# A change to a kernel

A Trainium2 kernel in raw Bass. Each change is traced through the code before it is run; then its result is given, and at the end why.

## The inputs

From the reference program:

~~~python
D_MODEL = 2048
BATCH = 1
SEQ = 256
DEPTH = 2
CHUNK = 64
Q_BLOCK = 128
MLA_HEADS = 8
Q_LORA = 512
KV_LORA = 256
NOPE_DIM = 128
ROPE_DIM = 64
QK_HEAD = NOPE_DIM + ROPE_DIM
MLA_V_DIM = 128
MLA_WIDTH = MLA_HEADS * MLA_V_DIM
ROPE_BASE = 10000.0
GLA_HEADS = 4
GLA_DK = 128
GLA_DV = 256
GLA_K_WIDTH = GLA_HEADS * GLA_DK
GLA_WIDTH = GLA_HEADS * GLA_DV
GATE_RANK = 16
GATE_TAU = 16.0
MIX_WIDTH = MLA_WIDTH + GLA_WIDTH
IN_SPLITS = (Q_LORA, KV_LORA, ROPE_DIM, GLA_K_WIDTH, GLA_K_WIDTH, GLA_WIDTH, GATE_RANK, GLA_WIDTH)
IN_DIM = sum(IN_SPLITS)
D_FF = 5632
CONV_W = 3
NORM_EPS = 1e-6
kernel_name = "hybrid_mla_gla_convffn_trunk"
_drawn_inputs = setup_inputs
def setup_inputs(seed: int = 0) -> dict:
    key = jax.random.key(seed)
    ks = jax.random.split(key, 24)
    L = DEPTH
    def nrm(k, shape, fan_in):
        return jax.random.normal(k, shape, jnp.float32) * (fan_in ** -0.5)
    def gain(k, shape):
        return 1.0 + 0.02 * jax.random.normal(k, shape, jnp.float32)
    x = jax.random.normal(ks[0], (BATCH, SEQ, D_MODEL), jnp.float32)
    positions = jnp.broadcast_to(jnp.arange(SEQ, dtype=jnp.int32), (BATCH, SEQ))
    return {
        "x": x,
        "positions": positions,
        "attn_norm": gain(ks[1], (L, D_MODEL)),
        "w_in": nrm(ks[2], (L, D_MODEL, IN_DIM), D_MODEL),
        "cq_norm": gain(ks[3], (L, Q_LORA)),
        "w_uq": nrm(ks[4], (L, Q_LORA, MLA_HEADS * QK_HEAD), Q_LORA),
        "ckv_norm": gain(ks[5], (L, KV_LORA)),
        "w_ukv": nrm(ks[6], (L, KV_LORA, MLA_HEADS * (NOPE_DIM + MLA_V_DIM)), KV_LORA),
        "q_norm": gain(ks[7], (L, QK_HEAD)),
        "k_norm": gain(ks[8], (L, QK_HEAD)),
        "w_gate": nrm(ks[9], (L, GATE_RANK, GLA_K_WIDTH), GATE_RANK),
        "b_gate": 0.1 * jax.random.normal(ks[10], (L, GLA_K_WIDTH), jnp.float32),
        "gla_out_norm": gain(ks[11], (L, GLA_DV)),
        "mla_out_norm": gain(ks[12], (L, MLA_WIDTH)),
        "w_out": nrm(ks[13], (L, MIX_WIDTH, D_MODEL), MIX_WIDTH),
        "ffn_norm": gain(ks[14], (L, D_MODEL)),
        "w_up": nrm(ks[15], (L, D_MODEL, 2 * D_FF), D_MODEL),
        "conv_w": nrm(ks[16], (L, CONV_W, 2 * D_FF), CONV_W),
        "conv_b": 0.02 * jax.random.normal(ks[17], (L, 2 * D_FF), jnp.float32),
        "w_down": nrm(ks[18], (L, D_FF, D_MODEL), D_FF),
    }
def setup_inputs(seed=0):
    import zlib
    import numpy as np
    out = dict(_drawn_inputs(seed))
    spreads = {}
    factors = {'cq_norm': 4.569,
     'q_norm': 4.064,
     'k_norm': 4.696,
     'gla_out_norm': 5.676,
     'mla_out_norm': 3.046,
     'ffn_norm': 3.231,
     'conv_b': 3.091}
    for name, (base, spread) in spreads.items():
        noise = np.random.default_rng([zlib.crc32(name.encode()), seed]).standard_normal(out[name].shape)
        drawn = base * np.exp(spread * noise) if base else spread * noise
        out[name] = __import__('jax').numpy.asarray(drawn.astype(out[name].dtype))
    for name, factor in factors.items():
        out[name] = (out[name] * factor).astype(out[name].dtype)
    return out
~~~

## The kernel

This version passes the check below. Parts that the changes do not touch are left out, as marked.

~~~python
from contextlib import ExitStack
import numpy as np
import concourse.bass as bass
from concourse import mybir
F32 = mybir.dt.float32
F32R = mybir.dt.float32r
I32 = mybir.dt.int32
ACT = mybir.ActivationFunctionType
ALU = mybir.AluOpType
AX_X = mybir.AxisListType.X
P = 128
T = 256
TT = T // P
D = 2048
KT = D // P
DEPTH = 2
# ... lines 17 to 19 left out
QK = NOPE + ROPE
GH, GDK, GDV, RANK, TAU, CHUNK = 4, 128, 256, 16, 16.0, 64
GK_W, GV_W = GH * GDK, GH * GDV
C_CQ, C_CKV = 0, Q_LORA
C_KR = C_CKV + KV_LORA
C_GQ = C_KR + ROPE
C_GK = C_GQ + GK_W
C_GV = C_GK + GK_W
# ... lines 28 to 33 left out
CONV = 3
SLOTS = 3
WORDS = 2048
K_TOK = [0, 6, 10]
K_MISC = 4
K_FEAT = K_TOK[2] + 4
K_UKV = K_FEAT + 18
K_UQ = K_UKV + HEADS // 4
# ... lines 42 to 55 left out
assert DEPTH == 2
# ... lines 57 to 62 left out
ROW_LOADS = 11 + 3 * DEPTH
TWO_PI = 6.283185307179586
TURN_PARTS = (6.28125, 0.0019350051879882812, 3.01991598196686e-07)
NEARLY_PI = 3.1415925
ROUNDER = 12582912.0
ROPE_BASE = 10000.0
G_ATTN, G_FFN, G_CQ, G_CKV, G_MLA, G_GLA, G_QN, G_QR, G_KN, G_KR = 0, 16, 32, 36, 38, 46, 48, 49, 50, 51
GAINS = 52
FT2 = 2 * FT
PARAMS = GAINS + (CONV + 1) * FT2
CO_ID, CO_ONES, CO_SUF, CO_ROT, CO_IND, CO_FREQ, CO_EPS, CO_EPSQ, CO_ONE_HOT = 0, P, 2 * P, 3 * P, 4 * P, 4 * P + 2, 4 * P + 3, 4 * P + 4, 4 * P + 5
CONSTS = 4 * P + 8
class Signal:
    def __init__(self, sem, n):
        self.sem, self.n = sem, n
    def at(self, turn, count):
        return turn * self.n + count
def trunk_program(nc, t, out):
    with ExitStack() as ctx:
        def sb(name, shape, dt=F32):
            return ctx.enter_context(nc.sbuf_tensor(name, shape, dt))
        def semaphore(name):
            return ctx.enter_context(nc.semaphore(name))
        def signal(name, n):
            return Signal(semaphore(name), n)
        raw = sb("raw", [P, SLOTS, WORDS])
        hi = sb("hi", [P, SLOTS, WORDS], F32R)
        lo = sb("lo", [P, SLOTS, WORDS], F32R)
        xT = sb("xT", [P, KT, T])
        hx = sb("hx", [P, KT, 2 * T], F32R)
        mid = sb("mid", [P, 2 * GROUP, 2 * T], F32R)
        z = sb("z", [P, 18, T])
        zm = sb("zm", [P, T])
        qkn = sb("qkn", [P, 16, T])
        gv = sb("gv", [P, TT, GV_W])
        v = sb("v", [P, TT, HEADS * VD])
        half = sb("half", [P, 2, 2, T])
        sq = sb("sq", [P, 2, 2, T])
        gains = sb("gains", [P, GAINS])
        conv_p = sb("conv_p", [P, CONV + 1, 2, GROUP])
        params_all = sb("params_all", [P, DEPTH, PARAMS])
        cst = sb("cst", [P, CONSTS])
# ... lines 105 to 110 stand in the diff
        rows = gv[:, :, :].rearrange("p a b -> p (a b)")
        gk = qkn[:, 8:12, :].rearrange("p a b -> p (a b)").rearrange("p (t c) -> p t c", t=TT)
        la = qkn[:, 12:16, :].rearrange("p a b -> p (a b)").rearrange("p (t c) -> p t c", t=TT)
        state = v[:, 0, :].rearrange("p (h e) -> p h e", h=GH)
        oT = qkn[:, 0:8, :].rearrange("p (e h) t -> p e (h t)", e=2)
        qn = gv[:, :, :].rearrange("p a b -> p (a b)").rearrange("p (h t) -> p h t", t=T)
# ... lines 117 to 130 left out
        ubuf = [x[:, 0:2 * (T + CONV - 1)].rearrange("p (a t) -> p a t", a=2) for x in (vflat[:, 1024:2048], qkn_flat)]
        conv_all = params_all[:, :, GAINS:PARAMS].rearrange("p l (j s f) -> p l j s f", j=CONV + 1, s=2)
        ident = cst[:, CO_ID:CO_ID + P]
        ones = cst[:, CO_ONES:CO_ONES + P]
        to_column = [cst[:, CO_ONE_HOT + 1 - i:CO_ONE_HOT + 3 - i] for i in range(2)]
        suf = cst[:, CO_SUF:CO_SUF + P]
        rot = cst[:, CO_ROT:CO_ROT + P]
        ind = cst[:, CO_IND:CO_IND + 2]
        freq = cst[:, CO_FREQ:CO_FREQ + 1]
        eps = cst[:, CO_EPS:CO_EPS + 1]
        eps_q = cst[:, CO_EPSQ:CO_EPSQ + 1]
# ... lines 142 to 149 left out
        G = ctx.enter_context(nc.psum_tensor("G", [P, 4, 512], F32))
        X = ctx.enter_context(nc.psum_tensor("X", [P, 4, 512], F32))
        def h_slot(which, tile):
            return (tile + 8 * which) % KT
        def turn_of(j):
            return (j + 4) % 8
        def normed_at(j):
            order = [4, 5, 6, 0, 7, 1, 2, 3]
            return sum(3 if i >= 4 else 1 for i in order[:order.index(j) + 1])
# ... lines 159 to 165 stand in the diff
        def out_bank(n):
            return G[:, n % 4, :] if n < 6 else X[:, n % 4, :]
        def bank2(u):
            if u >= U_FFN and (u - U_FFN) % 4 >= 2:
                return X[:, 2 * (u % 2):2 * (u % 2) + 2, :]
            return G[:, 2 * (u % 2):2 * (u % 2) + 2, :]
        def head_parts(buf, k):
            rows = buf[:, k % SLOTS, 0:4 * 2 * QK].rearrange("p (a c) -> p a c", a=4)
            as_loaded = rows.rearrange("p a (h c) -> p a h c", h=2)
            for a, b in ((0, NOPE), (NOPE, QK)):
                used = rows[:, :, 2 * a:2 * b].rearrange("p a (h c) -> p a h c", h=2)
                yield used, as_loaded[:, :, :, a:b]
        raw_landed = [semaphore(f"raw_landed{s}") for s in range(SLOTS)]
        hi_ready = semaphore("hi_ready")
        lo_ready = semaphore("lo_ready")
        slot_free = semaphore("slot_free")
        unit_done = semaphore("unit_done")
        unit_free = semaphore("unit_free")
        half_copied = semaphore("half_copied")
# ... lines 185 to 191 stand in the diff
        x_turned = semaphore("x_turned")
        x_copied = semaphore("x_copied")
        out_turned = semaphore("out_turned")
        out_copied = [semaphore(f"out_copied{i}") for i in range(2)]
        out_stored = semaphore("out_stored")
        params_set = signal("params_set", 1)
        gate_landed = signal("gate_landed", 32)
        misc_landed = [signal(f"misc_landed{i}", 16) for i in range(2)]
        in_squared = signal("in_squared", 8)
        in_square_used = signal("in_square_used", 6)
# ... lines 202 to 270 left out
        x_added = semaphore("x_added")
# ... lines 272 to 283 left out
        w_in = t["w_in"].rearrange("l (k p) n -> l p k n", p=P)
# ... lines 285 to 302 left out
        def _(sp):
            def load(r, k, shape, src, at_start=False):
                n = shape[0] * shape[1]
                dst = raw[:, k % SLOTS, 0:n].rearrange("p (a b) -> p a b", a=shape[0])
                sp.wait_ge(lo_ready, r * SLOTS + k + 1)
# ... lines 308 to 320 stand in the diff
                sp.dma_start(rows[at:at + n, 0:DEPTH * P].rearrange("a (l b) -> a l b", l=DEPTH),
                             src.rearrange("l (a b) -> a l b", b=P)).then_inc(rows_landed, 16)
            for l in range(DEPTH):
                row(l, G_ATTN, 16, t["attn_norm"][(l + 1) % DEPTH].rearrange("(a b) -> a b", b=P))
            both_rows(G_FFN, 16, t["ffn_norm"])
# ... lines 326 to 329 left out
            for col, name in ((G_QN, "q_norm"), (G_KN, "k_norm")):
                both_rows(col, 1, t[name][:, 0:NOPE])
                for i in range(2):
                    sp.dma_start(rows[col + 1:col + 2, 0:DEPTH * P].rearrange("a (l b) -> a l b", l=DEPTH)[:, :, i * ROPE:(i + 1) * ROPE],
                                 t[name][:, NOPE:QK].rearrange("l (a b) -> a l b", b=ROPE)).then_inc(rows_landed, 16)
            for l in range(DEPTH):
                at = (DEPTH + l * (CONV + 1)) * P
                sp.dma_start(rows[0:FT2, at:at + CONV * P].rearrange("a (j b) -> a j b", j=CONV),
                             t["conv_w"][l].rearrange("j (a b) -> a j b", b=P)).then_inc(rows_landed, 16)
                sp.dma_start(rows[0:FT2, at + CONV * P:at + (CONV + 1) * P],
                             t["conv_b"][l].rearrange("(a b) -> a b", b=P)).then_inc(rows_landed, 16)
            def up(l, g, par, r, k, ur, u):
                for f in range(2):
                    for side in range(2):
                        for h in range(2):
                            load(r, k + 4 * f + 2 * side + h, (8, 256),
                                 w_up[bass.ds(l, 1), :, 8 * h:8 * h + 8,
                                      bass.ds(g * (GROUP * P) + (f * 256 + side * D_FF), 256)])
            def down(l, g, par, r, k, ur, u):
# ... lines 349 to 362 stand in the diff
                    sp.wait_ge(lo_ready, r * SLOTS + k + 1)
                    for a, b, c0 in ((0, ROPE, C_KR), (ROPE, ROPE + RANK, C_A)):
                        src = w_in[L, :, 8 * h:8 * h + 8, c0:c0 + b - a].rearrange("o p k n -> p (o k) n")
                        if a == 0:
                            sp.dma_start(dst[:, :, a:b], src).then_inc(raw_landed[k % SLOTS], 16)
                        else:
                            sp.dma_start(dst[:, :, a:b], src).then_inc(misc_landed[h].sem, 16)
                tokens_block(1)
                tokens_block(2)
                for i, c0 in enumerate(FEAT_COLS):
                    for h in range(2):
                        load(r, K_FEAT + 2 * i + h, (8, 256), w_in[L, :, 8 * h:8 * h + 8, c0:c0 + 256], c0 + h == 0)
                for j in range(2):
                    load(r, K_UKV + j, (2, 1024), w_ukv[L, :, :, 1024 * j:1024 * j + 1024])
                for j in range(4):
                    load(r, K_UQ + j, (4, 384), w_uq[L, :, :, 384 * j:384 * j + 384])
                for h in (1, 0):
                    for i in range(8):
                        load(r, K_OUT + 8 * (1 - h) + i, (8, 256), w_out[L, :, 8 * h:8 * h + 8, 256 * i:256 * i + 256],
                             i + h == 0)
                mlp_order(sp, l, up, down)
                first_chunks(r, CHUNKS, DEPTH - 1)
            for n in range(8):
                g, i = n // 2, n % 2
                if n < OUT_BY_ACT:
                    sp.wait_ge(out_copied[0], n + 1)
                else:
                    sp.wait_ge(out_copied[1], n + 1 - OUT_BY_ACT)
                sp.dma_start(out[0, i * P:(i + 1) * P, 512 * g:512 * g + 512], out_tok(n)).then_inc(out_stored, 16)
            sp.wait_ge(out_stored, 16 * 8)
        @block.gpsimd
        def _(pool):
# ... lines 395 to 401 left out
            sum_squares(in_squared, in_square_used, 0)
            for l in range(DEPTH):
# ... lines 404 to 411 left out
                def o_round_off(h):
                    m = 8 + 2 * h
                    pool.wait_ge(o_high.sem, o_high.at(l, h + 1))
                    pool.tensor_tensor(hx[:, m:m + 2, T:2 * T], oT[:, :, h * T:(h + 1) * T],
                                       hx[:, m:m + 2, 0:T].bitcast(F32), ALU.subtract).then_inc(o_ready.sem, 1)
# ... lines 417 to 429 left out
                sum_squares(in_squared, in_square_used, l + 1)
        @block.scalar
        def _(act):
# ... lines 433 to 437 left out
            def split(r, k, l=None):
                n = WORDS
                if k in (K_MISC, K_MISC + 1):
                    n = 640
                    act.wait_ge(misc_landed[k - K_MISC].sem, misc_landed[k - K_MISC].at(l, 16))
                act.wait_ge(raw_landed[k % SLOTS], (r + k // SLOTS + 1) * 16)
                act.wait_ge(slot_free, r * SLOTS + k + 1)
                if K_UQ <= k < K_OUT:
                    for (_, part), (dst, _) in zip(head_parts(raw, k), head_parts(hi, k)):
                        ins = act.activation(dst, part, ACT.Copy)
                    ins.then_inc(hi_ready, 1)
                else:
                    act.activation(hi[:, k % SLOTS, 0:n], raw[:, k % SLOTS, 0:n], ACT.Copy).then_inc(hi_ready, 1)
            def copy_half(u, banks=2):
                act.activation(half[:, u % 2, 0:banks, :], bank2(u)[:, 0:banks, T:2 * T],
                               ACT.Copy).then_inc(half_copied, 1)
            def square_x(squared, used, turn, i):
                if i >= 2:
                    act.wait_ge(used.sem, used.at(turn, i - 1))
                act.activation(sq[:, i % 2, :, :], xT[:, 2 * i:2 * i + 2, :], ACT.Square).then_inc(squared.sem, 1)
# ... lines 458 to 462 left out
            def round_x(which, i, gain_at):
                for j in range(2):
                    tile = 2 * i + j
                    act.activation(hx[:, h_slot(which, tile), 0:T], xT[:, tile, :], ACT.Copy,
                                   scale=gain_at[:, tile:tile + 1]).then_inc(h_high.sem, 1)
            def mid_round(l, g, par, f):
                act.wait_ge(product_done.sem, product_done.at(l * NG + g, f + 1))
                m = GROUP * par + 2 * f
                act.activation(mid[:, m:m + 2, 0:T], yu, ACT.Copy).then_inc(mid_high.sem, 1)
            def up(l, g, par, r, k, ur, u):
                turn = l * NG + g
                for s in range(8):
                    split(r, k + s + 2)
# ... lines 476 to 483 left out
                    if s % 2:
                        act.wait_ge(slot_free, r * SLOTS + (k + s + 1 + SLOTS))
# ... lines 486 to 489 left out
            def down(l, g, par, r, k, ur, u):
                for q in range(4):
                    split(r, k + q + 2)
                    if q == 1 and k + 4 < CHUNKS:
                        mid_round(l, g + 1, 1 - par, 1)
                    if k + 4 == CHUNKS:
                        for i in ((), (0, 1), (2, 3), (4, 5, 6, 7))[q]:
# ... lines 497 to 516 stand in the diff
                    act.wait_ge(unit_done, l * MID_UNITS + 4 + j + 1)
                    copy_half(U_UQ + 2 * j)
                    split(r, K_UQ + j + 2)
                    act.wait_ge(slot_free, r * SLOTS + K_UQ + j + 1 + SLOTS)
                    copy_half(U_UQ + 2 * j + 1, 1)
                def copy_ukv(j):
                    for i in range(2):
                        act.wait_ge(unit_done, l * MID_UNITS + 2 * j + i + 1)
                        copy_half(U_UKV + 3 * j + i)
                        if i == 0:
                            split(r, K_UKV + j + 2)
# ... lines 528 to 533 left out
                def o_round(h):
                    act.wait_ge(o_gated.sem, o_gated.at(l, h + 1))
                    act.activation(hx[:, 8 + 2 * h:10 + 2 * h, 0:T], oT[:, :, h * T:(h + 1) * T], ACT.Copy).then_inc(o_high.sem, 1)
# ... lines 537 to 539 left out
                    if turn_of(j) >= 1:
                        act.wait_ge(qk_summed.sem, qk_summed.at(l, turn_of(j)))
                    heads = qn[:, 2 * j:2 * j + 2, :] if j < 4 else kn[:, 2 * j - 8:2 * j - 6, :]
                    act.activation(sq[:, 0, :, :], heads, ACT.Square).then_inc(qk_squared.sem, 1)
                    act.activation(sq[:, 1, 0, :], qkr[:, j, :], ACT.Square).then_inc(qk_squared.sem, 1)
                def qk_mean_root(j):
# ... lines 546 to 552 stand in the diff
                    split(r, k + 2)
                act.wait_ge(slot_free, r * SLOTS + K_MISC + 2 + SLOTS)
                act.activation(rs[0:80, 0:T], X[0:80, 1, T:2 * T], ACT.Copy).then_inc(misc_half.sem, 1)
                for q in range(4):
                    split(r, K_TOK[1] + q + 2)
                act.wait_ge(gate_logits.sem, gate_logits.at(l, 1))
                act.activation(la, X[:, 2:4, :], ACT.Abs).then_inc(gate_soft.sem, 1)
                split(r, K_TOK[2] + 2)
                act.wait_ge(gate_soft.sem, gate_soft.at(l, 1))
                act.activation(la, la, ACT.Exp, scale=-1.0).then_inc(gate_soft.sem, 1)
                split(r, K_TOK[2] + 3)
                act.wait_ge(gate_soft.sem, gate_soft.at(l, 2))
                act.activation(la, la, ACT.Ln, bias=ones[:, 0:1]).then_inc(gate_soft.sem, 1)
                for q in range(2, 4):
                    split(r, K_TOK[2] + q + 2)
# ... lines 568 to 572 left out
                for i in range(9):
                    split(r, K_FEAT + 2 * i + 2)
                    split(r, K_FEAT + 2 * i + 3)
                    act.wait_ge(slot_free, r * SLOTS + K_FEAT + 2 * i + 2 + SLOTS)
# ... lines 577 to 591 left out
                    if i == 6:
                        for n in range(3):
                            act.wait_ge(c_scaled.sem, c_scaled.at(l, 2 * n + 2))
                            act.activation(mid[:, 2 * n:2 * n + 2, 0:T], z[:, Z_CQ + 2 * n:Z_CQ + 2 * n + 2, :], ACT.Copy).then_inc(c_high.sem, 1)
# ... lines 596 to 598 left out
                    if i == 7:
# ... lines 600 to 604 left out
                        for i in range(2):
                            act.activation(qkr[64 * i:64 * i + 64, 4:8, :],
                                           zm[0:64, :].rearrange("p (o t) -> p o t", o=1).to_broadcast([64, 4, T]),
                                           ACT.Copy).then_inc(kr_spread.sem, 1)
# ... lines 609 to 626 left out
                for j in range(4):
# ... lines 628 to 630 left out
                    split(r, K_OUT + j + 2)
                def exps(h):
# ... lines 633 to 635 left out
                    for b in range(TT):
# ... lines 637 to 642 left out
                split(r, K_OUT + 6)
                for h in range(HEADS):
# ... lines 645 to 649 left out
                    act.activation(probT[:, h % 2, 0:3 * P], X[:, 2, 0:3 * P], ACT.Copy).then_inc(probs_copied.sem, 1)
                    if h in (1, 3, 5):
                        split(r, K_OUT + 7 + h // 2)
# ... lines 653 to 658 left out
                for i in range(4):
                    act.wait_ge(a_scaled.sem, a_scaled.at(l, 2 * i + 2))
                    act.activation(hx[:, 2 * i:2 * i + 2, 0:T], qn[:, 2 * i:2 * i + 2, :], ACT.Copy).then_inc(a_high.sem, 1)
# ... lines 662 to 670 left out
                act.wait_ge(slot_free, r * SLOTS + K_FFN + SLOTS)
# ... lines 672 to 676 left out
            for n in range(OUT_BY_ACT):
                act.wait_ge(out_turned, n + 1)
                act.activation(out_tok(n), out_bank(n), ACT.Copy).then_inc(out_copied[0], 1)
        @block.vector
        def _(dve):
            def split(r, k):
                n = 640 if k in (K_MISC, K_MISC + 1) else WORDS
                s = k % SLOTS
                dve.wait_ge(hi_ready, r * SLOTS + k + 1)
                if K_UQ <= k < K_OUT:
                    for (_, part), (h, _), (dst, _) in zip(head_parts(raw, k), head_parts(hi, k), head_parts(lo, k)):
                        ins = dve.tensor_tensor(dst, part, h.bitcast(F32), ALU.subtract)
                    ins.then_inc(lo_ready, 1)
                else:
                    dve.tensor_tensor(lo[:, s, 0:n], raw[:, s, 0:n], hi[:, s, 0:n].bitcast(F32),
                                      ALU.subtract).then_inc(lo_ready, 1)
            def add_halves(u, dst, banks=2):
                dve.tensor_tensor(dst, bank2(u)[:, 0:banks, 0:T], half[:, u % 2, 0:banks, :],
# ... lines 695 to 706 left out
            def round_off_x(turn, which, i, gain_at):
                dve.wait_ge(h_high.sem, h_high.at(turn, 16 * which + 2 * i + 2))
                for j in range(2):
                    tile = 2 * i + j
                    h = hx[:, h_slot(which, tile), :]
                    dve.scalar_tensor_tensor(h[:, T:2 * T], xT[:, tile, :], gain_at[:, tile:tile + 1],
                                             h[:, 0:T].bitcast(F32), ALU.mult, ALU.subtract).then_inc(h_ready.sem, 1)
# ... lines 714 to 720 left out
            def mid_round_off(l, g, par, f):
                m = GROUP * par + 2 * f
                dve.wait_ge(mid_high.sem, mid_high.at(l * NG + g, f + 1))
                dve.tensor_tensor(mid[:, m:m + 2, T:2 * T], yu, mid[:, m:m + 2, 0:T].bitcast(F32),
                                  ALU.subtract).then_inc(mid_ready.sem, 1)
            def up(l, g, par, r, k, ur, u):
# ... lines 727 to 731 left out
                for s in range(8):
                    split(r, k + s + 2)
# ... lines 734 to 737 left out
                    if s % 2 == 0:
                        continue
# ... lines 740 to 749 left out
                    add_halves(un, ub[:, :, CONV - 1:CONV - 1 + T])
# ... lines 751 to 754 left out
                    dve.tensor_tensor(*scaled(ub[:, :, CONV - 1:CONV - 1 + T])).then_inc(conv_step.sem, 1)
                    for n, j in enumerate((2, 1, 0)):
                        dve.wait_ge(conv_step.sem, conv_step.at(turn, step + 2 * n + 1))
                        for i in range(2):
                            tap = conv_p[:, j, side, 2 * f + i:2 * f + i + 1]
                            if n == 0:
                                dve.tensor_scalar(y[:, i, :], ub[:, i, j:j + T], tap,
                                                  conv_p[:, CONV, side, 2 * f + i:2 * f + i + 1],
# ... lines 763 to 769 left out
            def down(l, g, par, r, k, ur, u):
                for q in range(4):
                    if k + q + 2 <= CHUNKS:
                        split(r, k + q + 2)
# ... lines 774 to 777 left out
                    for i in range(2):
                        if i == 0:
                            dve.wait_ge(unit_done, l * MID_UNITS + g * 4 + (8 + q + 1))
                        else:
                            dve.wait_ge(slot_free, r * SLOTS + (k + q + 1 + SLOTS))
                        add_to_x(l, u + 2 * q + i, g * 8 + (16 + 2 * q + i), 4 * q + 2 * i)
                    if k + q + 2 > CHUNKS:
                        split(r, k + q + 2)
                    if k + 4 == CHUNKS and q >= 1:
                        round_off_x(l + 1, 0, 2 * q - 2, gains[:, G_ATTN:G_ATTN + KT])
                        round_off_x(l + 1, 0, 2 * q - 1, gains[:, G_ATTN:G_ATTN + KT])
                if k + 4 == CHUNKS:
                    round_off_x(l + 1, 0, 6, gains[:, G_ATTN:G_ATTN + KT])
                    round_off_x(l + 1, 0, 7, gains[:, G_ATTN:G_ATTN + KT])
            dve.sem_inc(lo_ready, SLOTS)
            dve.sem_inc(unit_free, 2)
            dve.memset(zm[64:96, :], 1.0).then_inc(zeroed, 1)
            dve.wait_ge(zeroed, 1)
# ... lines 796 to 825 stand in the diff
                            dve.scalar_tensor_tensor(la, X[:, 2:4, :], 0.0, la, ALU.min, ALU.subtract).then_inc(gate_log.sem, 1)
                    dve.wait_ge(slot_free, r * SLOTS + K_TOK[j] + 4 + SLOTS)
                    if j == 0:
                        norm_scale_x(l, 0)
                    dst = gk if j == 0 else gv[:, :, 512 * (j - 1):512 * j]
                    for b in range(TT):
                        ins = dve.tensor_scalar(dst[:, b, :], bank2(U_TOK + j)[:, b, :], x_scale_rows[:, b:b + 1], None, ALU.mult)
# ... lines 833 to 859 left out
                for s in range(2):
                    split(r, K_MISC + s + 2)
# ... lines 862 to 875 left out
                dve.tensor_scalar(rs[:, T:2 * T], rs[:, T:2 * T], ROUNDER, None, ALU.subtract).then_inc(angle_step.sem, 1)
                for i, part in enumerate(TURN_PARTS):
                    dve.wait_ge(angle_step.sem, angle_step.at(l, 4 + i))
                    dve.scalar_tensor_tensor(sin[:, :], rs[:, T:2 * T], -part, sin[:, :], ALU.mult, ALU.add).then_inc(angle_step.sem, 1)
# ... lines 880 to 887 left out
                for i in range(9):
                    split(r, K_FEAT + 2 * i + 2)
                    split(r, K_FEAT + 2 * i + 3)
# ... lines 891 to 906 left out
                    if i == 6:
                        for n in range(3):
                            dve.wait_ge(c_high.sem, c_high.at(l, n + 1))
                            dve.tensor_tensor(mid[:, 2 * n:2 * n + 2, T:2 * T], z[:, Z_CQ + 2 * n:Z_CQ + 2 * n + 2, :],
                                              mid[:, 2 * n:2 * n + 2, 0:T].bitcast(F32), ALU.subtract).then_inc(c_ready.sem, 1)
# ... lines 912 to 915 left out
                def uq_out(j):
                    dve.wait_ge(half_copied, l * HALF_COPIES + H_UQ + 2 * j + 1)
                    add_halves(U_UQ + 2 * j, qn[:, 2 * j:2 * j + 2, :])
                    split(r, K_UQ + j + 2)
                    dve.wait_ge(half_copied, l * HALF_COPIES + H_UQ + 2 * j + 2)
                    add_halves(U_UQ + 2 * j + 1, qkr[:, j:j + 1, :], 1)
                def ukv_out(j):
                    for i in range(2):
                        dve.wait_ge(half_copied, l * HALF_COPIES + H_UKV + 2 * j + i + 1)
                        add_halves(U_UKV + 3 * j + i, kn[:, 4 * j + 2 * i:4 * j + 2 * i + 2, :])
                        if i == 0:
                            split(r, K_UKV + j + 2)
                    dve.wait_ge(slot_free, r * SLOTS + K_UKV + j + 1 + SLOTS)
# ... lines 929 to 964 left out
                def out_g(i):
                    dve.wait_ge(slot_free, r * SLOTS + K_OUT + i + 1 + SLOTS)
# ... lines 967 to 1024 left out
                def probs_normed(h):
# ... lines 1026 to 1029 left out
                    for b in range(TT):
                        part = prob[:, h % 2, 0:P] if b == 0 else prob[:, h % 2, P:3 * P]
                        dve.tensor_scalar(part, part, rsum[:, at + b:at + b + 1], None, ALU.mult).then_inc(probs_ready.sem, 1)
# ... lines 1033 to 1035 left out
                split(r, K_OUT + 6)
                for h in range(HEADS):
# ... lines 1038 to 1043 left out
                    if h in (1, 3, 5):
                        split(r, K_OUT + 7 + h // 2)
# ... lines 1046 to 1050 left out
                def a_round_off(i):
                    dve.wait_ge(a_high.sem, a_high.at(l, i + 1))
                    dve.tensor_tensor(hx[:, 2 * i:2 * i + 2, T:2 * T], qn[:, 2 * i:2 * i + 2, :],
                                      hx[:, 2 * i:2 * i + 2, 0:T].bitcast(F32), ALU.subtract).then_inc(a_ready.sem, 1)
# ... lines 1055 to 1061 left out
                for i in range(8):
                    if i < 7:
                        split(r, K_OUT + 8 + i + 2)
                    dve.wait_ge(slot_free, r * SLOTS + K_OUT + 8 + i + 1 + SLOTS)
                    add_to_x(l, U_OUT + 8 + i, 8 + i, 2 * i)
                    if i == 7:
                        split(r, K_OUT + 8 + i + 2)
                    if 1 <= i <= 4:
                        round_off_x(l, 1, i - 1, gains[:, G_FFN:G_FFN + KT])
                for side in range(2):
                    dve.memset(ubuf[side][:, :, 0:CONV - 1], 0.0).then_inc(pads_zeroed.sem, 1)
                dve.wait_ge(pads_zeroed.sem, pads_zeroed.at(l, 2))
                for i in range(4, 8):
                    round_off_x(l, 1, i, gains[:, G_FFN:G_FFN + KT])
# ... lines 1076 to 1081 left out
        def _(pe):
            def take(r, k):
                pe.wait_ge(lo_ready, r * SLOTS + (k + 1 + SLOTS))
                return hi[:, k % SLOTS, :], lo[:, k % SLOTS, :]
            def tile_pass(bank, w_hi, w_lo, x2, first, last):
                pe.matmul(bank, w_hi, x2, start=first, stop=False)
                return pe.matmul(bank[:, T:2 * T], w_lo, x2[:, 0:T], start=False, stop=last)
            def norm_sums(l, which, squared, used, turn):
# ... lines 1090 to 1096 left out
                if which == 0:
                    for b in range(TT):
# ... lines 1099 to 1104 left out
            def pair_chunk(r, k, u, slots, first, last, ready=None, ready_at=0, tiles=(0, 1)):
                w_hi, w_lo = take(r, k)
                for i in tiles:
                    for a in range(8):
# ... lines 1109 to 1111 left out
                        mm = tile_pass(bank2(u)[:, i, :], w_hi[:, at:at + P], w_lo[:, at:at + P],
                                       hx[:, slots + a, :], first and a == 0, last and a == 7)
                if 1 in tiles:
                    mm.then_inc(slot_free, 1)
# ... lines 1116 to 1127 left out
            def down(l, g, par, r, k, ur, u):
                pe.wait_ge(mid_ready.sem, mid_ready.at(l * NG + g, 2))
                for q in range(4):
                    w_hi, w_lo = take(r, k + q)
                    for i in range(4):
# ... lines 1133 to 1135 left out
                        for a in range(GROUP):
                            at = a * 512 + i * P
                            mm = tile_pass(bank2(un)[:, i % 2, :], w_hi[:, at:at + P], w_lo[:, at:at + P],
                                           mid[:, GROUP * par + a, :], a == 0, a == GROUP - 1)
                        if i == 1:
                            mm.then_inc(unit_done, 1)
# ... lines 1142 to 1174 stand in the diff
                                x_hi, x_lo = (hx[:, kt, b * T + i * P:b * T + (i + 1) * P] for b in range(2))
                                bank = bank2(U_TOK + j)[:, i, :]
                                pe.matmul(bank, x_hi, w_hi[:, 512 * a:512 * a + 512], start=kt == 0, stop=False)
                                pe.matmul(bank, x_lo, w_hi[:, 512 * a:512 * a + 512], start=False, stop=False)
                                mm = pe.matmul(bank, x_hi, w_lo[:, 512 * a:512 * a + 512], start=False, stop=kt == KT - 1)
                        mm.then_inc(slot_free, 1)
                def update(n):
                    if n >= 1:
                        pe.wait_ge(state_ready.sem, state_ready.at(l, 4 * n))
                    lanes, i = slice(64 * (n % 2), 64 * (n % 2) + 64), n // 2
# ... lines 1185 to 1209 left out
                tokens_block(0)
                norm_sums(l, 0, in_squared, in_square_used, l)
                for h in range(2):
                    w_hi, w_lo = take(r, K_MISC + h)
                    for a in range(8):
                        kt = 8 * h + a
                        mm = tile_pass(X[0:80, 1, :], w_hi[:, 80 * a:80 * a + 80], w_lo[:, 80 * a:80 * a + 80],
# ... lines 1217 to 1222 stand in the diff
                    mm = pe.matmul(X[:, 2 + i, :], zm[64:64 + RANK + 1, i * P:(i + 1) * P], wg[64:64 + RANK + 1, :],
                                   start=True, stop=True)
                mm.then_inc(gate_logits.sem, 1)
                tokens_block(2)
                pe.wait_ge(gate_log.sem, gate_log.at(l, 1))
                for i in range(TT):
                    pe.matmul(X[:, 2 + i, :], suf, la[:, i, :], start=True, stop=True)
                for h in range(GH):
                    for i in range(TT):
# ... lines 1232 to 1254 left out
                def uq(j):
                    w_hi, w_lo = take(r, K_UQ + j)
                    for i in range(3):
# ... lines 1258 to 1260 left out
                        for a in range(4):
                            at = a * 384 + i * P
                            mm = tile_pass(bank2(un)[:, i % 2, :], w_hi[:, at:at + P], w_lo[:, at:at + P],
# ... lines 1264 to 1266 left out
                    mm.then_inc(slot_free, 1)
                def ukv(j):
                    w_hi, w_lo = take(r, K_UKV + j)
                    for i in range(4):
# ... lines 1271 to 1273 left out
                        for a in range(2):
                            at = a * 1024 + i * 256
                            mm = tile_pass(bank2(un)[:, i % 2, :], w_hi[:, at:at + P], w_lo[:, at:at + P],
# ... lines 1277 to 1281 left out
                    for a in range(2):
                        wv_hi, wv_lo = (w[:, a * 1024:(a + 1) * 1024].rearrange("p (h c) -> p h c", h=4)[:, :, NOPE:]
                                        for w in (w_hi, w_lo))
                        for i in range(TT):
# ... lines 1286 to 1290 left out
                    mm.then_inc(slot_free, 1)
                def qk_sum(j):
# ... lines 1293 to 1300 left out
                    for b in range(TT):
                        tokens = slice(b * P, (b + 1) * P)
# ... lines 1303 to 1399 left out
            for n in range(8):
                pe.wait_ge(unit_free, UNITS * DEPTH + (2 if n >= 6 else 0))
# ... lines 1402 to 1409 left out
    at = np.arange(P)
# ... lines 1411 to 1438 left out
~~~

## The check

Each version is built for the chip and then run in the instruction-level simulator with its race detector on. The run must end, and the outputs must be finite and agree with the reference within bounds. A version can fail by a data race, a semaphore race, a deadlock, NaN or inf, wrong values, a read of memory that it has not written, or a refusal by the build. The simulator fills memory that was never written with NaN and refuses most reads of bytes that still belong to an earlier tile. The race detector takes semaphore waits and drains, with what follows from them, as order. Queue order serves between TensorE's matmuls and transposes, except in the row-tile case below; on another engine it does not order a compute instruction's write after an earlier compute instruction's read, whatever the distance. It also counts as data races, when nothing orders them, two engines on one PSUM bank and 32-partition quadrant, reads included; two matmuls from different row tiles of one tiling mode into one bank and quadrant; and two Pool instructions in which different Q7 cores both read or both write the same 16 partitions, the cores being counted from each operand's start partition. A wait on an engine's compute instruction covers its earlier compute instructions. Most reads of SBUF or PSUM bytes last written under another tensor's name are refused, padding included.

## Change 1, to the kernel above

~~~diff
--- before.py
+++ after.py
@@ -105,6 +105,7 @@
         cos = sb("cos", [P, T])
         sin = sb("sin", [P, T])
         x_scale = sb("x_scale", [P, T])
+        first_gain = sb("first_gain", [P, KT])
         rs = sb("rs", [P, 2 * T])
         small = sb("small", [P, 68])
         xtok = [z[:, 0:8, :].rearrange("p a b -> p (a b)"), qkn[:, 0:8, :].rearrange("p a b -> p (a b)")]
@@ -159,7 +160,7 @@
         def gain(col):
             return gains[:, col:col + 1]
         def x_bank(s):
-            return (X, G)[s // 4][:, s % 4, :]
+            return X[:, s % 6, :] if s % 6 < 4 else G[:, s % 6 - 2, :]
         OUT_BY_ACT = 5
         def out_tok(n):
             return xtok[n % 2][:, (n // 2) * 512:(n // 2 + 1) * 512]
@@ -185,7 +186,13 @@
         const_landed = semaphore("const_landed")
         rows_landed = semaphore("rows_landed")
         at_column_0 = semaphore("at_column_0")
-        x_landed = semaphore("x_landed")
+        x_landed = [semaphore(f"x_landed{i}") for i in range(4)]
+        gain_landed = semaphore("gain_landed")
+        gain_turned = semaphore("gain_turned")
+        gain_copied = semaphore("gain_copied")
+        head_landed = semaphore("head_landed")
+        head_high = semaphore("head_high")
+        head_low = semaphore("head_low")
         zeroed = semaphore("zeroed")
         rows_turned = semaphore("rows_turned")
         rows_copied = semaphore("rows_copied")
@@ -308,13 +315,28 @@
                 if at_start:
                     sp.sem_inc(at_column_0, 1)
                 sp.dma_start(dst, src.rearrange("o p k n -> p (o k) n")).then_inc(raw_landed[k % SLOTS], 16)
-            sp.dma_start(cst[:, :], t["consts"]).then_inc(const_landed, 16)
-            for i in range(TT):
-                sp.dma_start(xtok[i], t["x"][0, i * P:(i + 1) * P, :]).then_inc(x_landed, 16)
+            def x_block(b):
+                for i in range(TT):
+                    sp.dma_start(xtok[i][:, 512 * b:512 * b + 512],
+                                 t["x"][0, i * P:(i + 1) * P, 512 * b:512 * b + 512]).then_inc(x_landed[b], 16)
             def first_chunks(r, k, layer, which=(0, 1)):
                 for q in which:
                     load(r, k + q, (4, 512), w_in[layer:layer + 1, :, 4 * q:4 * q + 4, C_GK:C_GK + 512])
-            first_chunks(0, 0, 0, (0,))
+            sp.dma_start(cst[:, :], t["consts"]).then_inc(const_landed, 16)
+            sp.dma_start(rows[0:KT, P:2 * P], t["attn_norm"][0].rearrange("(a b) -> a b", b=P)).then_inc(gain_landed, 16)
+            x_block(0)
+            for h in range(2):
+                dst = raw[:, 0, 1024 * h:1024 * h + 1024].rearrange("p (a b) -> p a b", a=2)
+                src = w_in[0, :, 2 * h:2 * h + 2, C_GK:C_GK + 512]
+                if h == 0:
+                    sp.dma_start(dst, src).then_inc(head_landed, 16)
+                else:
+                    sp.dma_start(dst, src).then_inc(raw_landed[0], 16)
+            x_block(1)
+            first_chunks(0, 0, 0, (1,))
+            x_block(2)
+            load(0, 2, (4, 512), w_in[0:1, :, 8:12, C_GK:C_GK + 512])
+            x_block(3)
             def row(l, at, n, src):
                 sp.dma_start(rows[at:at + n, l * P:(l + 1) * P], src).then_inc(rows_landed, 16)
             def both_rows(at, n, src):
@@ -349,14 +371,13 @@
                 for q in range(4):
                     load(r, k + q, (4, 512),
                          w_down[bass.ds(l, 1), :, bass.ds(g * GROUP, GROUP), 512 * q:512 * q + 512])
-            first_chunks(0, 0, 0, (1,))
             for l in range(DEPTH):
                 L, r = bass.ds(l, 1), l * ROUNDS
                 def tokens_block(j, first=0):
                     for q in range(first, 4):
                         c0 = C_GK + 512 * j
                         load(r, K_TOK[j] + q, (4, 512), w_in[L, :, 4 * q:4 * q + 4, c0:c0 + 512])
-                tokens_block(0, 2)
+                tokens_block(0, 3 if l == 0 else 2)
                 for h in range(2):
                     k = K_MISC + h
                     dst = raw[:, k % SLOTS, 0:8 * 80].rearrange("p (a b) -> p a b", a=8)
@@ -497,20 +518,19 @@
                             act.wait_ge(unit_free, ur * 2 + u + i + 3)
                             square_x(in_squared, in_square_used, l + 1, i)
                             round_x(0, i, gains[:, G_ATTN:G_ATTN + KT])
-            split(0, 0)
-            for i in range(3):
-                act.wait_ge(x_copied, i + 1)
-                square_x(in_squared, in_square_used, 0, i)
-            act.wait_ge(rows_copied, DEPTH)
+            act.wait_ge(slot_free, 1)
+            act.wait_ge(head_landed, 16)
+            act.activation(hi[:, 0, 0:1024], raw[:, 0, 0:1024], ACT.Copy).then_inc(head_high, 1)
+            act.wait_ge(gain_copied, 1)
             for i in range(8):
                 act.wait_ge(x_copied, i + 1)
-                round_x(0, i, params_all[:, DEPTH - 1, G_ATTN:G_ATTN + KT])
-                if i == 1:
-                    square_x(in_squared, in_square_used, 0, 3)
-                    split(0, 1)
-                if i % 2:
-                    act.wait_ge(x_copied, 5 + i // 2)
-                    square_x(in_squared, in_square_used, 0, 4 + i // 2)
+                round_x(0, i, first_gain)
+                if i == 0:
+                    act.wait_ge(raw_landed[0], 16)
+                    act.activation(hi[:, 0, 1024:2048], raw[:, 0, 1024:2048], ACT.Copy).then_inc(hi_ready, 1)
+                if i in (2, 4):
+                    split(0, i // 2)
+                square_x(in_squared, in_square_used, 0, i)
             for l in range(DEPTH):
                 r = l * ROUNDS
                 def copy_uq(j):
@@ -546,7 +566,7 @@
                     act.wait_ge(qk_summed.sem, qk_summed.at(l, turn_of(j) + 1))
                     act.activation(norms[:, 4 * j:4 * j + 4], X[:, j % 2, 0:4], ACT.Sqrt, bias=eps_q if j < 4 else eps,
                                    scale=1.0 if j < 4 else 1.0 / QK).then_inc(qk_root.sem, 1)
-                for k in range(4):
+                for k in range(1 if l == 0 else 0, 4):
                     split(r, k + 2, l)
                 norm_mean_root(l, 0)
                 for k in range(K_MISC, K_MISC + 2):
@@ -796,30 +816,43 @@
             def x_out(s):
                 dve.wait_ge(x_turned, s + 1)
                 dve.tensor_copy(xT[:, 2 * s:2 * s + 2, :], x_bank(s).rearrange("p (a t) -> p a t", a=2)).then_inc(x_copied, 1)
-            for s in range(4):
-                x_out(s)
-            split(0, 0)
-            for l in range(DEPTH):
-                dve.wait_ge(rows_turned, l + 1)
-                dve.tensor_copy(params_all[:, l, :], X[:, l, 0:PARAMS]).then_inc(rows_copied, 1)
-            x_out(4)
-            x_out(5)
-            dve.wait_ge(rows_copied, DEPTH)
-            for i in range(8):
-                round_off_x(0, 0, i, params_all[:, DEPTH - 1, G_ATTN:G_ATTN + KT])
-                if i == 0:
-                    x_out(6)
-                    x_out(7)
-                if i == 1:
-                    split(0, 1)
+            dve.wait_ge(gain_turned, 1)
+            dve.tensor_copy(first_gain[:, :], G[:, 0, 0:KT]).then_inc(gain_copied, 1)
+            for h in range(2):
+                x_out(h)
+                if h == 0:
+                    dve.wait_ge(head_high, 1)
+                else:
+                    dve.wait_ge(hi_ready, 1)
+                part = slice(1024 * h, 1024 * h + 1024)
+                dve.tensor_tensor(lo[:, 0, part], raw[:, 0, part], hi[:, 0, part].bitcast(F32),
+                                  ALU.subtract).then_inc((head_low, lo_ready)[h], 1)
+                if h == 0:
+                    dve.wait_ge(gain_copied, 1)
+                round_off_x(0, 0, h, first_gain)
+            for h in range(1, 4):
+                x_out(2 * h)
+                x_out(2 * h + 1)
+                round_off_x(0, 0, 2 * h, first_gain)
+                if h < 3:
+                    split(0, h)
+                round_off_x(0, 0, 2 * h + 1, first_gain)
             for l in range(DEPTH):
                 r, ur = l * ROUNDS, l * PAIRS
+                if l == 0:
+                    split(r, K_TOK[0] + 3)
+                    for i in range(DEPTH):
+                        dve.wait_ge(rows_turned, i + 1)
+                        dve.tensor_copy(params_all[:, i, :], X[:, 2 + i, 0:PARAMS]).then_inc(rows_copied, 1)
+                    dve.wait_ge(rows_copied, DEPTH)
                 dve.wait_ge(h_ready.sem, h_ready.at(l, 16))
                 dve.tensor_copy(gains[:, :], params_all[:, bass.ds(l, 1), 0:GAINS]
                                 .rearrange("p o g -> p (o g)")).then_inc(params_set.sem, 1)
                 dve.wait_ge(params_set.sem, params_set.at(l, 1))
                 def tokens_out(j):
                     for q in range(4):
+                        if j == 0 and l == 0 and q < 2:
+                            continue
                         split(r, K_TOK[j] + q + 2)
                         if j == 2 and q == 1:
                             dve.wait_ge(gate_soft.sem, gate_soft.at(l, 3))
@@ -1142,33 +1175,51 @@
                     mm.then_inc(slot_free, 1)
             pe.sem_inc(slot_free, SLOTS)
             pe.wait_ge(const_landed, 16)
-            pe.wait_ge(x_landed, 32)
-            for s in range(8):
+            pe.wait_ge(gain_landed, 16)
+            pe.transpose(G[:, 0, 0:KT], rows[0:KT, P:2 * P], ident[0:KT, 0:KT]).then_inc(gain_turned, 1)
+            def turn_x(s):
+                pe.wait_ge(x_landed[s // 2], 32)
+                if s >= 6:
+                    pe.wait_ge(x_copied, s - 5)
                 for j in range(2):
                     for i in range(TT):
                         mm = pe.transpose(x_bank(s)[:, j * T + i * P:j * T + (i + 1) * P],
                                           xtok[i][:, (2 * s + j) * P:(2 * s + j + 1) * P], ident)
                 mm.then_inc(x_turned, 1)
-            pe.wait_ge(rows_landed, ROW_LOADS * 16)
-            for l in range(DEPTH):
-                pe.wait_ge(x_copied, l + 1)
-                pe.transpose(X[:, l, 0:GAINS], rows[0:GAINS, l * P:(l + 1) * P], ident[0:GAINS, 0:GAINS])
-                for j in range(CONV + 1):
-                    at = (DEPTH + l * (CONV + 1) + j) * P
-                    mm = pe.transpose(X[:, l, GAINS + j * FT2:GAINS + (j + 1) * FT2], rows[0:FT2, at:at + P],
-                                      ident[0:FT2, 0:FT2])
-                mm.then_inc(rows_turned, 1)
-            pe.wait_ge(rows_copied, DEPTH)
-            pe.wait_ge(x_copied, 6)
+            def turn_rows():
+                pe.wait_ge(rows_landed, ROW_LOADS * 16)
+                pe.wait_ge(x_copied, 4)
+                for l in range(DEPTH):
+                    pe.transpose(X[:, 2 + l, 0:GAINS], rows[0:GAINS, l * P:(l + 1) * P], ident[0:GAINS, 0:GAINS])
+                    for j in range(CONV + 1):
+                        at = (DEPTH + l * (CONV + 1) + j) * P
+                        mm = pe.transpose(X[:, 2 + l, GAINS + j * FT2:GAINS + (j + 1) * FT2], rows[0:FT2, at:at + P],
+                                          ident[0:FT2, 0:FT2])
+                    mm.then_inc(rows_turned, 1)
+            turn_x(0)
+            turn_x(1)
+            pe.wait_ge(gain_copied, 1)
             for l in range(DEPTH):
                 r, ur = l * ROUNDS, l * PAIRS
                 def tokens_block(j):
                     if j > 0:
                         bank_free(ur, U_TOK + j)
                     for q in range(4):
-                        w_hi, w_lo = take(r, K_TOK[j] + q)
+                        if j == 0 and l == 0 and q == 0:
+                            pe.wait_ge(head_low, 1)
+                            w_hi, w_lo = hi[:, 0, :], lo[:, 0, :]
+                        else:
+                            w_hi, w_lo = take(r, K_TOK[j] + q)
                         for a in range(4):
                             kt = 4 * q + a
+                            if j == 0 and l == 0 and a == 2:
+                                if q == 0:
+                                    take(r, K_TOK[j])
+                                if q < 3:
+                                    turn_x(2 * q + 2)
+                                    turn_x(2 * q + 3)
+                                else:
+                                    turn_rows()
                             if j == 0 and a % 2 == 0:
                                 pe.wait_ge(h_ready.sem, h_ready.at(l, kt + 2))
                             for i in range(TT):
@@ -1217,6 +1268,8 @@
                                        hx[:, kt, :], kt == 0, kt == KT - 1)
                     mm.then_inc(slot_free, 1)
                 tokens_block(1)
+                if l == 0:
+                    pe.wait_ge(rows_copied, DEPTH)
                 pe.wait_ge(misc_ready.sem, misc_ready.at(l, 1))
                 pe.wait_ge(gate_landed.sem, gate_landed.at(l, 32))
                 for i in range(TT):
~~~

### Trace

1. Hunks in order.
- SBUF gains `first_gain` [P, KT].
- `x_bank(s)` becomes X[s%6] for s%6 < 4, else G[s%6-2]. So s=0..3 use X0..X3, s=4,5 use G2,G3, and s=6,7 use X0,X1.
- `x_landed` becomes four semaphores. The names `gain_*` and `head_*` are added.
- SP: x is loaded in four column blocks. A DMA puts attn_norm[0] in `rows[0:KT, P:2 * P]`, chunk 0 comes in two halves, and chunks 1 and 2 come early. `tokens_block(0, 3)` serves l=0.
- ACT: chunk 0 is rounded in halves, splits 1 and 2 sit in the round loop, and the layer 0 loop starts at k=1.
- DVE: `first_gain` is copied from G0 and x_out, splits and round-offs interleave. Parameter copies move to X2,X3 inside l=0, and `tokens_out(0)` skips two splits.
- PE: a gain transpose into G0, turns inside `tokens_block(0)`, `turn_rows` at q=3, and a `rows_copied` wait after `tokens_block(1)`.

2. Space. Bytes per partition: raw, hi and lo 73728; xT 16384; hx 32768; mid 16384 (GROUP is 4, since a group is two f of 256 columns); z 18432; zm 1024; qkn 16384; gv 8192; v 8192; half 4096; sq 4096. That is 199680. Add gains 208, conv_p 128, params_all 2*404*4 = 3232, cst 2080, cos, sin and x_scale 3072, rs 2048, small 272 and first_gain 64. The total is 210784 against about 208 KiB, so it fits.

3. Are the new x loads waited for in full? Each `x_landed[b]` gets 16 from i=0 and 16 from i=1, and `turn_x(s)` waits 32 on b = s//2. Block b holds columns 512b..512b+511. Tiles 2s and 2s+1 for s=2b,2b+1 are exactly those columns. Closed.

4. Chunk 0. Half 0 increments head_landed and half 1 increments raw_landed[0], each to 16. ACT waits each before its half. DVE subtracts half 0 after head_high and half 1 after hi_ready 1, then increments head_low and lo_ready. PE uses kt=0,1 (columns 0..1023) after `head_low`. Before a=2, `take(r, K_TOK[j])` waits lo_ready 4 = 3 initial + 1. The source w_in[0, :, 2h:2h+2, 512 columns] is [128,2,512], as is the destination. Counts and shapes agree.

5. Chunk counts afterwards. SP loads chunks 1, 2, then 3 from `tokens_block(0, 3)`. ACT splits 1 (i=2), 2 (i=4), then 3, 4, 5. DVE splits 1, 2 (h=1,2), then 3, then 4 and 5 in `tokens_out(0)` at q=2,3. Every chunk is split once and in order on both engines.

6. Does the interleaving cycle? `turn_x(0)` and `turn_x(1)` come before tokens. At q=0, a=0 needs h_ready 2, from round-off 0, which needs ACT's `round_x(0, 0)` after gain_copied and x_copied 1. The a=2 stop needs lo_ready 4. ACT gives hi_ready at i=0 after raw_landed[0], and DVE has already done x_out(1), whose turn precedes tokens. PE then turns 2,3. DVE does x_out(2), x_out(3), round-off 2, then split 1 after ACT's split at i=2.
At q=1, take(1) and h_ready 6 are both met by those, and PE turns 4,5. At q=2, take(2) needs split 2, which follows x_out(5), and PE turns 6,7 after x_copied 1 and 2. At q=3, take(3) needs ACT split 3, gated by slot_free 4, which q=0 supplied, and raw chunk 3, gated by lo_ready 4. `turn_rows` needs x_copied 4. No cycle appears. The squares wait for Pool's sum_squares, which depends only on ACT squares as far as printed.

7. PSUM banks. G0 is read by DVE for first_gain, and PE waits `gain_copied` before token matmuls. G2,G3 receive turns 4,5 during block 0. Unit U_TOK's value is in left-out lines, so a parity putting block 0 in G2,G3 is not shown. Unit U_TOK+1 comes after h_ready 16, which DVE posts after x_out(7), so all x copies are covered. X2,X3 are rewritten by `turn_rows` after x_copied 4. The gate matmuls into X2,X3 come after `rows_copied`. The misc matmul writes X1, copied out before h_ready 16. The bank `norm_sums` uses is left out, so no finding rests on it.

8. `rows` is the gv buffer, and now DMAs fill it at different stages. The first writes `rows[0:KT, P:2 * P]`, partitions 0..15, columns 128..255. The surviving loop is `row(l, G_ATTN, 16, t["attn_norm"][(l + 1) % DEPTH]...)` with `rows[at:at + n, l * P:(l + 1) * P]`. For l=0 it writes rows[0:16, 0:128] with attn_norm[1]. For l=1 it writes rows[0:16, 128:256] with attn_norm[0]. The second rectangle is exactly that of the gain DMA. The values are equal, but the bytes are written twice.

9. Does anything order that second write after PE's read `pe.transpose(G[:, 0, 0:KT], rows[0:KT, P:2 * P], ...)`? PE waits only const_landed and `gain_landed` before it and increments gain_turned. Between the gain DMA and `row(1, ...)`, SP waits only in load(0,1), lo_ready 2, and load(0,2), lo_ready 3. Both are met by `dve.sem_inc(lo_ready, SLOTS)` at DVE's start, before DVE waits gain_turned. The x and head DMAs have no wait. SP never waits gain_landed, gain_turned or gain_copied there. The first wait that implies PE progress is lo_ready 4 for chunk 3, issued after all the row loads. So PE's read and the DMA write are unordered.

10. The two writes are unordered as well. By the Trainium skill's DMA page, two DMAs on one queue are not ordered in completion; what orders them is a wait on the first's semaphore by the issuing engine, or a wait that follows from it. No such wait is printed. Equal contents would keep the numbers right but do not supply order.

11. Weighing. Chunk accounting, x blocks, space and dependencies hold on the printed lines. The overlap on rows[0:16, 128:256] holds on every schedule, since no semaphore path joins the gain transpose or gain DMA to the later row DMA. The race detector should report it at startup, ahead of any output comparison. The forecast is a data race.

Verdict before the run: it fails with a data race (chance of passing: 6 in 100).

### Result

The version failed with a data race.

~~~text
RaceCondition: Single-core race (core 0)
WRITE(gv) without proper synchronization with prior op READ(gv) which is PE instruction #1, but this WRITE is only synchronized with PE instructions through #0. The current op is SDMA packets on HWDGE queue of SP (qSPDynamicHW) engines 0,1,2,3,4,5,6,7,8,9,10,11,12,13,14,15 (#15 on engine 0).
Prior Instruction I-7365 :  PE Matmult wait:S[gain_landed]>=16 out=[dt.float32@G_set:[[2048, 128], [1, 16]]] in=[dt.float32@cst_set:[[520, 16], [1, 16]], dt.float32@gv_set+128:[[2048, 16], [1, 128]]] start_tensor_calc=True stop_tensor_calc=True is_transpose=True tile_size=(32, 128) tile_position=(0, 0)  update:S[gain_turned]++1
Current Instruction I-69 :  SP DMACopy out=[dt.float32@gv_set+128:[[2048, 16], [1, 128]]] in=[dt.float32@in_attn_norm_set:[[128, 16], [1, 128]]] queue=qSPDynamicHW mode=Copy oob_is_err=True cce_op=AluOpType.bypass single_packet=False ant_dge_precooked=True  update:S[rows_landed]+=16
~~~

## Trying a fix

Steps 8 to 10 found it: I-7365 is the gain transpose reading `rows[0:KT, P:2 * P]` (gv+128), I-69 the `row(1, ...)` load over it. SP must wait `gain_turned` 1 first, which orders both DMA writes too and leaves ROW_LOADS alone.

~~~diff
--- before.py
+++ after.py
@@ -338,4 +338,5 @@
             load(0, 2, (4, 512), w_in[0:1, :, 8:12, C_GK:C_GK + 512])
             x_block(3)
+            sp.wait_ge(gain_turned, 1)
             def row(l, at, n, src):
                 sp.dma_start(rows[at:at + n, l * P:(l + 1) * P], src).then_inc(rows_landed, 16)
~~~

PE raises `gain_turned` after waiting `gain_landed` 16, so the wait puts the row load after both the gain DMA and the read. PE's transpose needs only `const_landed` and `gain_landed`, both issued earlier by SP, so no cycle forms, and no count or space changes. The run had stopped early: the bank of `norm_sums`, in left-out lines, could still clash with the parameter copies in X2 and X3. A pass is likely. Chance of passing: 85 in 100.

The patched version passed the check.

The pass confirms the order: SP's wait on `gain_turned` puts the row load after the read and the gain DMA; the version was not run on a chip. The patch cures the fault but holds every row load, though only the load of `row(1, ...)` writes bytes that the gain transpose reads. A wait placed just before `row(1, ...)` would do and would free the load of `row(0, ...)`; SP issues in order, so the later ones would still be held. Dropping the load of `row(1, ...)` and lowering `ROW_LOADS` by one would need no wait, since PE has waited for `gain_landed` before it reads those bytes again. The forecast's doubt about `norm_sums` was a guess at left-out lines; no clash showed.

## Why change 1 failed

The rule is the check's own: only waits, drains and what follows from them order two engines, so a DMA write over bytes that PE reads needs a wait that follows from the read. Before the change each rectangle of `rows` was loaded once, and PE read none until `rows_landed` reached its full count.

By the code, the first copy has landed before PE reads, and the second writes equal values. The reported race therefore likely changes no result on a chip (not run).

The trace in hindsight. The forecast was right. Steps 8 and 9 decided it: they found the identical rectangle and showed that SP does not wait for the transpose. Recounted: 210784 bytes against about 208 KiB, `lo_ready` waits of 2, 3 and then 4 for chunk 3, and splits 0 to 5 once each.

Step 10's second fault, the two unordered DMA writes, was real under the DMA page, though the message does not report it. In the patched version the same wait orders them, since PE waits for `gain_landed` before it raises `gain_turned`. Step 6 on Pool's squares and step 7 on the bank of `U_TOK` and of `norm_sums` rested on left-out lines. The pass of the patched version, which leaves those lines alone, settles these doubts for the check only.

To carry over. When an early DMA copy of some data is added to a staging buffer, compute the rectangles of every later load into that buffer, and for each overlap find the issuing engine's wait that covers the early copy's reader. Equal contents do not supply that order.
